# Rescheduling the last head's hand-over to the output projection: gate-phase weight split, recurrence tail, low-part split, and the matmul insert positions of units 4 to 6

A Trainium2 kernel in raw Bass, reviewed for correctness before it was run.

## The reference

~~~python
import jax, jax.numpy as jnp
from jax import lax
import numpy as np
D_MODEL = 2048
BATCH = 1
SEQ = 512
DEPTH = 1
DEC_BATCH = 8
DEC_SEQ = 1
PAST_LEN = 2048
PAGE_SIZE = 128
D_ATT = D_MODEL // 2
D_LRU = D_MODEL - D_ATT
HEAD_DIM = 128
N_ATT_HEADS = D_ATT // HEAD_DIM
N_LRU_BLOCKS = 8
LRU_BLOCK = D_LRU // N_LRU_BLOCKS
CONV_W = 4
LRU_C = 8.0
D_FF = 4 * D_MODEL
Q_BLOCK = 128
D_IN_COLS = 3 * D_ATT + N_ATT_HEADS + 2 * D_LRU
EPS = 1e-6
NEG_INF = -1e30
kernel_name = 'hymba_rglru_fox_decode_step'
def rms_norm(x, g):
    xf = x.astype(jnp.float32)
    y = xf * lax.rsqrt(jnp.mean(xf * xf, axis=-1, keepdims=True) + EPS)
    return (y * g.astype(jnp.float32)).astype(x.dtype)
def causal_conv(x, buf, w, b):
    T = x.shape[1]
    xp = jnp.concatenate([buf.astype(x.dtype), x], axis=1)
    out = b
    for j in range(CONV_W):
        out = out + w[j] * xp[:, j:j + T]
    return out.astype(x.dtype), xp[:, T:]
def rg_lru(x, h0, wa, ba, wx, bx, lam):
    B, T, _ = x.shape
    xb = x.reshape(B, T, N_LRU_BLOCKS, LRU_BLOCK)
    r = jax.nn.sigmoid((jnp.einsum('btnc,ncd->btnd', xb, wa).reshape(B, T, D_LRU) + ba).astype(jnp.float32))
    i = jax.nn.sigmoid((jnp.einsum('btnc,ncd->btnd', xb, wx).reshape(B, T, D_LRU) + bx).astype(jnp.float32))
    log_a = -LRU_C * r * jax.nn.softplus(-lam.astype(jnp.float32))
    a = jnp.exp(log_a)
    b_in = jnp.sqrt(-jnp.expm1(2.0 * log_a)) * i * x.astype(jnp.float32)
    def step(h, ab):
        a_t, b_t = ab
        h = a_t * h + b_t
        return h, h
    h_T, hs = lax.scan(step, h0.astype(jnp.float32), (a.swapaxes(0, 1), b_in.swapaxes(0, 1)))
    return hs.swapaxes(0, 1).astype(x.dtype), h_T.astype(x.dtype)
def fox_block(q_blk, q_pos, Fq, k_all, v_all, Fk, k_pos):
    s = jnp.einsum('bqhd,bkhd->bhqk', q_blk.astype(jnp.float32), k_all.astype(jnp.float32)) * (HEAD_DIM ** -0.5)
    s = s + (Fq.transpose(0, 2, 1)[:, :, :, None] - Fk.transpose(0, 2, 1)[:, :, None, :])
    mask = k_pos[None, :] <= q_pos[:, None]
    s = jnp.where(mask[None, None], s, NEG_INF)
    p = jax.nn.softmax(s, axis=-1)
    return jnp.einsum('bhqk,bkhd->bqhd', p, v_all.astype(jnp.float32))
def forgetting_attention(q, k_all, v_all, logf_all, n_past):
    B, Tq = q.shape[0], q.shape[1]
    Tk = k_all.shape[1]
    F = jnp.cumsum(logf_all.astype(jnp.float32), axis=1)
    Fq = F[:, n_past:]
    k_pos = jnp.arange(Tk)
    q_pos = n_past + jnp.arange(Tq)
    qb = Q_BLOCK if Tq % Q_BLOCK == 0 else Tq
    nb = Tq // qb
    qs = q.reshape(B, nb, qb, N_ATT_HEADS, HEAD_DIM).swapaxes(0, 1)
    Fqs = Fq.reshape(B, nb, qb, N_ATT_HEADS).swapaxes(0, 1)
    qps = q_pos.reshape(nb, qb)
    out = lax.map(lambda a: fox_block(a[0], a[2], a[1], k_all, v_all, F, k_pos), (qs, Fqs, qps))
    return out.swapaxes(0, 1).reshape(B, Tq, D_ATT).astype(q.dtype)
def hybrid_layer(x, past_k, past_v, past_logf, conv_buf, h0,
                 g_mix, w_in, b_f, w_conv, b_conv, w_gate_a, b_gate_a, w_gate_x, b_gate_x,
                 lru_lambda, g_att_out, g_lru_out, w_out, g_ffn, w_up, w_down):
    B, T, _ = x.shape
    xn = rms_norm(x, g_mix)
    z = jnp.einsum('btd,dc->btc', xn, w_in)
    cuts = [D_ATT, 2 * D_ATT, 3 * D_ATT, 3 * D_ATT + N_ATT_HEADS, 3 * D_ATT + N_ATT_HEADS + D_LRU]
    q, k, v, f_logit, xl, gl = jnp.split(z, cuts, axis=-1)
    q = q.reshape(B, T, N_ATT_HEADS, HEAD_DIM)
    k = k.reshape(B, T, N_ATT_HEADS, HEAD_DIM)
    v = v.reshape(B, T, N_ATT_HEADS, HEAD_DIM)
    logf = jax.nn.log_sigmoid((f_logit + b_f).astype(jnp.float32)).astype(x.dtype)
    if past_k is None:
        n_past = 0
        k_all, v_all, logf_all = k, v, logf
    else:
        n_past = past_k.shape[1]
        k_all = jnp.concatenate([past_k.astype(k.dtype), k], axis=1)
        v_all = jnp.concatenate([past_v.astype(v.dtype), v], axis=1)
        logf_all = jnp.concatenate([past_logf.astype(logf.dtype), logf], axis=1)
    att = forgetting_attention(q, k_all, v_all, logf_all, n_past)
    xc, new_buf = causal_conv(xl, conv_buf, w_conv, b_conv)
    hs, h_T = rg_lru(xc, h0, w_gate_a, b_gate_a, w_gate_x, b_gate_x, lru_lambda)
    lru = jax.nn.gelu(gl) * hs
    mix = jnp.concatenate([rms_norm(att, g_att_out), rms_norm(lru, g_lru_out)], axis=-1)
    x = x + jnp.einsum('btc,cd->btd', mix, w_out)
    hf = jnp.einsum('btd,df->btf', rms_norm(x, g_ffn), w_up)
    x = x + jnp.einsum('btf,fd->btd', jnp.square(jax.nn.relu(hf)), w_down)
    return x, k, v, logf, new_buf, h_T
def setup_inputs(seed: int = 0) -> dict:
    key = jax.random.key(seed)
    ks = jax.random.split(key, 32)
    n_pages = PAST_LEN // PAGE_SIZE
    n_used = DEC_BATCH * n_pages
    n_pool = (n_used * 5) // 4
    f32 = jnp.float32
    def nrm(k, shape, scale):
        return jax.random.normal(k, shape, f32) * scale
    x_prompt = nrm(ks[0], (BATCH, SEQ, D_MODEL), 1.0)
    x_sample = nrm(ks[1], (DEC_BATCH, DEC_SEQ, D_MODEL), 1.0)
    cache_k = nrm(ks[2], (DEPTH, n_pool, PAGE_SIZE, N_ATT_HEADS, HEAD_DIM), 1.0)
    cache_v = nrm(ks[3], (DEPTH, n_pool, PAGE_SIZE, N_ATT_HEADS, HEAD_DIM), 1.0)
    cache_logf = jax.nn.log_sigmoid(3.0 + nrm(ks[4], (DEPTH, n_pool, PAGE_SIZE, N_ATT_HEADS), 0.5))
    state_conv = nrm(ks[5], (DEPTH, DEC_BATCH, CONV_W - 1, D_LRU), 1.0)
    state_h = nrm(ks[6], (DEPTH, DEC_BATCH, D_LRU), 0.5)
    page_table = jax.random.permutation(ks[7], n_pool)[:n_used].reshape(DEC_BATCH, n_pages).astype(jnp.int32)
    g_mix = 1.0 + nrm(ks[8], (DEPTH, D_MODEL), 0.02)
    w_in = nrm(ks[9], (DEPTH, D_MODEL, D_IN_COLS), D_MODEL ** -0.5)
    b_f = 3.0 + nrm(ks[10], (DEPTH, N_ATT_HEADS), 0.3)
    w_conv = nrm(ks[11], (DEPTH, CONV_W, D_LRU), CONV_W ** -0.5)
    b_conv = nrm(ks[12], (DEPTH, D_LRU), 0.02)
    w_gate_a = nrm(ks[13], (DEPTH, N_LRU_BLOCKS, LRU_BLOCK, LRU_BLOCK), LRU_BLOCK ** -0.5)
    b_gate_a = nrm(ks[14], (DEPTH, D_LRU), 0.02)
    w_gate_x = nrm(ks[15], (DEPTH, N_LRU_BLOCKS, LRU_BLOCK, LRU_BLOCK), LRU_BLOCK ** -0.5)
    b_gate_x = nrm(ks[16], (DEPTH, D_LRU), 0.02)
    a_c = jax.random.uniform(ks[17], (DEPTH, D_LRU), f32, 0.9, 0.999)
    s = a_c ** (1.0 / LRU_C)
    lru_lambda = jnp.log(s) - jnp.log1p(-s)
    g_att_out = 1.0 + nrm(ks[18], (DEPTH, D_ATT), 0.02)
    g_lru_out = 1.0 + nrm(ks[19], (DEPTH, D_LRU), 0.02)
    w_out = nrm(ks[20], (DEPTH, D_ATT + D_LRU, D_MODEL), (D_ATT + D_LRU) ** -0.5)
    g_ffn = 1.0 + nrm(ks[21], (DEPTH, D_MODEL), 0.02)
    w_up = nrm(ks[22], (DEPTH, D_MODEL, D_FF), D_MODEL ** -0.5)
    w_down = nrm(ks[23], (DEPTH, D_FF, D_MODEL), D_FF ** -0.5)
    g_final = 1.0 + nrm(ks[24], (D_MODEL,), 0.02)
    return {'x_prompt': x_prompt, 'x_sample': x_sample, 'cache_k': cache_k, 'cache_v': cache_v,
            'cache_logf': cache_logf, 'state_conv': state_conv, 'state_h': state_h,
            'page_table': page_table, 'g_mix': g_mix, 'w_in': w_in, 'b_f': b_f,
            'w_conv': w_conv, 'b_conv': b_conv, 'w_gate_a': w_gate_a, 'b_gate_a': b_gate_a,
            'w_gate_x': w_gate_x, 'b_gate_x': b_gate_x, 'lru_lambda': lru_lambda,
            'g_att_out': g_att_out, 'g_lru_out': g_lru_out, 'w_out': w_out, 'g_ffn': g_ffn,
            'w_up': w_up, 'w_down': w_down, 'g_final': g_final}
def reference(x_prompt, x_sample, cache_k, cache_v, cache_logf, state_conv, state_h, page_table,
              g_mix, w_in, b_f, w_conv, b_conv, w_gate_a, b_gate_a, w_gate_x, b_gate_x,
              lru_lambda, g_att_out, g_lru_out, w_out, g_ffn, w_up, w_down, g_final):
    n_pages = page_table.shape[1]
    past_len = n_pages * cache_k.shape[2]
    xp, xs = x_prompt, x_sample
    pk, pv, pf, pc, ph = [], [], [], [], []
    sk, sv, sf, sc, sh = [], [], [], [], []
    for l in range(DEPTH):
        w = (g_mix[l], w_in[l], b_f[l], w_conv[l], b_conv[l], w_gate_a[l], b_gate_a[l],
             w_gate_x[l], b_gate_x[l], lru_lambda[l], g_att_out[l], g_lru_out[l], w_out[l],
             g_ffn[l], w_up[l], w_down[l])
        zero_buf = jnp.zeros((xp.shape[0], CONV_W - 1, D_LRU), xp.dtype)
        zero_h = jnp.zeros((xp.shape[0], D_LRU), xp.dtype)
        xp, k1, v1, f1, c1, h1 = hybrid_layer(xp, None, None, None, zero_buf, zero_h, *w)
        dec_b = xs.shape[0]
        past_k = cache_k[l][page_table].reshape(dec_b, past_len, N_ATT_HEADS, HEAD_DIM)
        past_v = cache_v[l][page_table].reshape(dec_b, past_len, N_ATT_HEADS, HEAD_DIM)
        past_f = cache_logf[l][page_table].reshape(dec_b, past_len, N_ATT_HEADS)
        xs, k2, v2, f2, c2, h2 = hybrid_layer(xs, past_k, past_v, past_f, state_conv[l], state_h[l], *w)
        pk.append(k1); pv.append(v1); pf.append(f1); pc.append(c1); ph.append(h1)
        sk.append(k2); sv.append(v2); sf.append(f2); sc.append(c2); sh.append(h2)
    y_prompt = rms_norm(xp, g_final)
    y_sample = rms_norm(xs, g_final)
    return (y_prompt, y_sample,
            jnp.stack(pk), jnp.stack(pv), jnp.stack(pf), jnp.stack(pc), jnp.stack(ph),
            jnp.stack(sk), jnp.stack(sv), jnp.stack(sf), jnp.stack(sc), jnp.stack(sh))
_drawn_inputs = setup_inputs
def setup_inputs(seed=0):
    import zlib
    import numpy as np
    out = dict(_drawn_inputs(seed))
    spreads = {}
    factors = {'b_gate_a': 8.0,
     'b_gate_x': 7.28,
     'g_att_out': 5.419,
     'g_lru_out': 5.305,
     'g_ffn': 3.652,
     'g_final': 2.783}
    for name, (base, spread) in spreads.items():
        noise = np.random.default_rng([zlib.crc32(name.encode()), seed]).standard_normal(out[name].shape)
        drawn = base * np.exp(spread * noise) if base else spread * noise
        out[name] = __import__('jax').numpy.asarray(drawn.astype(out[name].dtype))
    for name, factor in factors.items():
        out[name] = (out[name] * factor).astype(out[name].dtype)
    return out
~~~

## The kernel before

This version passed the check below.

Parts that the change does not touch are left out, as marked.

~~~python
from contextlib import ExitStack
import concourse.bass as bass
from concourse import mybir
F32 = mybir.dt.float32
F32R = mybir.dt.float32r
I32 = mybir.dt.int32
U32 = mybir.dt.uint32
ALU = mybir.AluOpType
ACT = mybir.ActivationFunctionType
AX = mybir.AxisListType
P = 128
EPS = 1e-6
NEG = -1e30
LRU_C = 8.0
def hymba_step(nc, x_prompt, x_sample, cache_k, cache_v, cache_logf, state_conv, state_h, page_table,
               g_mix, w_in, b_f, w_conv, b_conv, w_gate_a, b_gate_a, w_gate_x, b_gate_x, lru_lambda,
               g_att_out, g_lru_out, w_out, g_ffn, w_up, w_down, g_final,
               y_prompt, y_sample, new_k_p, new_v_p, new_f_p, new_conv_p, new_h_p,
               new_k_s, new_v_s, new_f_s, new_conv_s, new_h_s):
    SEQ, D = x_prompt.shape[1], x_prompt.shape[2]
    NB = x_sample.shape[0]
    T = SEQ + NB
    HT = T // 2
    HB = SEQ - HT
    KD = D // P
    NH, HD = cache_k.shape[3], cache_k.shape[4]
    DA = NH * HD
    NL = (D - DA) // P
    NPG = page_table.shape[1]
    FF = w_up.shape[2]
    CW = w_conv.shape[1]
    TT = SEQ // P
    SCALE = float(HD) ** -0.5
    CH = 8
    CF = 4
    NC = FF // P // CF
    NKS, NVS = 4, 4
    NHH = NH // 2
    VQ = P // NHH
# ... lines 40 to 46 left out
    COL_F, COL_X, COL_G = 3 * DA, 3 * DA + NH, 3 * DA + NH + NL * P
    U_Q, U_L = 0, NH
    U_O = U_L + 4 * NH
    U_F = U_O + KD
    U_A = U_O + CH
    T_F = U_O + 2 * KD
    KB = KD // 2
    PROD = 7
    UPS, DOWNS = PROD * CF // 2, KD // 2
    OPS = UPS + DOWNS
    SLOT = tuple(i % 3 for i in range(UPS)) + (2, 0, 1, 2, 1, 0, 1, 2)
    NB_RAW = 6
    BLOCKS = ((2, 1, 0, 3), (0, 4, 5, 2))
    DOWN_BLOCK = (3, 1, 2, 0, 2, 1, 0, 3)
    LOADS = tuple(b[r] for b in BLOCKS for r in (0, 2, 1, 3, 0)) + DOWN_BLOCK
    PER_CHUNK = [LOADS.count(b) for b in range(NB_RAW)]
    PER_DOWN = [DOWN_BLOCK.count(b) for b in range(NB_RAW)]
    R_CONV, R_BCONV = 0, CW * NL
    R_BA, R_BX, R_LAM = R_BCONV + NL, R_BCONV + 2 * NL, R_BCONV + 3 * NL
    R_GATT, R_GLRU = R_LAM + NL, R_LAM + 2 * NL
    R_GMIX = R_GLRU + NL
    R_GFFN, R_GFIN = R_GMIX + KD, R_GMIX + 2 * KD
    assert R_GFIN + KD == P
    xT_spill = nc.dram_tensor("xT_spill", [P, KD, T], F32, kind="Internal").ap()
    with ExitStack() as ctx:
        def sb(name, shape, dt=F32, scope=ctx):
            return scope.enter_context(nc.sbuf_tensor(name, shape, dt))
        def sem(name):
            return ctx.enter_context(nc.semaphore(name))
        PS = ctx.enter_context(nc.psum_tensor("PS", [P, 8, 512], F32))
        row_scope = ExitStack()
        sb("A_heads", [P, KD - 2, T], scope=row_scope)
        QROW = sb("QROW", [P, T], F32R, row_scope)
        FROW = sb("FROW", [P, T], F32R, row_scope)
        row_scope.close()
        A = sb("A", [P, KD, T])
        RAW = sb("RAW", [P, 2, 2048])
# ... lines 84 to 88 left out
        TMP = [TMP0, TMP1]
        tmp_scope.close()
        WH = [sb(f"WH{s}", [P, 2048], F32R) for s in (1, 0)][::-1]
        WL = [sb(f"WL{s}", [P, 2048], F32R) for s in (1, 0)][::-1]
# ... lines 93 to 95 left out
        PRM = sb("PRM", [P, P])
        first_scope, mix_scope, ffn_scope, x_scope = ExitStack(), ExitStack(), ExitStack(), ExitStack()
        XH = sb("XH", [P, KD, T], F32R, x_scope)
        XLF = sb("XLF", [P, KD, T], scope=tmp_scope)
        tmp_scope.close()
        XL = sb("XL", [P, KD, T], F32R, x_scope)
        loop_scope = ExitStack()
        PGT = sb("PGT", [1, NB * NPG], I32, loop_scope)
        SUF = sb("SUF", [P, NH, NB, NPG], scope=loop_scope)
        maskneg = sb("maskneg", [P, P], F32R, loop_scope)
        SEL = sb("SEL", [P, 2, NH], scope=loop_scope)
        SELQ = sb("SELQ", [P, 2], F32R, loop_scope)
        SELF = sb("SELF", [P, 1], F32R, loop_scope)
        FT = sb("FT", [P, TT, NH], scope=loop_scope)
        LS = sb("LS", [P, TT + 2, NH], scope=loop_scope)
        CPOS = sb("CPOS", [P, NL], scope=loop_scope)
        CNEG = sb("CNEG", [P, NL], scope=loop_scope)
        H0 = sb("H0", [P, NL, NB], scope=loop_scope)
        CST = sb("CST", [P, NL, NB * (CW - 1)], scope=loop_scope)
        XT = sb("XT", [P, TT, D], scope=first_scope)
        XS = sb("XS", [NB, D], scope=first_scope)
        PRW = sb("PRW", [P, P], scope=first_scope)
        XN0 = sb("XN0", [P, 2, T], scope=first_scope)
        RS0 = sb("RS0", [P, T], scope=first_scope)
        DG = sb("DG", [P, TT, P], scope=first_scope)
        DGS = sb("DGS", [NB, NB], scope=first_scope)
        MS0 = sb("MS0", [P, TT + 1], scope=first_scope)
        RK0 = sb("RK0", [P, TT + 1], scope=first_scope)
        FW = sb("FW", [P, KD, NH], scope=first_scope)
        FG = sb("FG", [P, KD, NH], scope=first_scope)
        BF = sb("BF", [P, 1], scope=first_scope)
        first_scope.close()
        LG = sb("LG", [P, P, NH], scope=first_scope)
        LT = sb("LT", [P, NH, P], scope=first_scope)
        MT = sb("MT", [P, NH, P], scope=first_scope)
        SHW = sb("SHW", [NB, NL * P], scope=first_scope)
        SCW = sb("SCW", [NB * (CW - 1), NL * P], scope=first_scope)
        YH = sb("YH", [P, T], scope=first_scope)
        FOLD = sb("FOLD", [P, NH], scope=first_scope)
        IDX = sb("IDX", [P, 1], U32, first_scope)
        TOT = sb("TOT", [P, NH], scope=first_scope)
# ... lines 137 to 139 left out
        YF = sb("YF", [P, TT + 2, NH], scope=first_scope)
        Z0, Z1, Z2 = (sb(f"Z{n}", [P, TT + 2, NH], scope=first_scope) for n in range(3))
        first_scope.close()
        KR = sb("KR", [P, NKS, NH * HD], scope=mix_scope)
        VR = sb("VR", [P, NVS, NH * HD], scope=mix_scope)
        PP = sb("PP", [P, NH, NPG], scope=mix_scope)
        VOS = sb("VOS", [P, 2, HD], scope=mix_scope)
        DEN = sb("DEN", [P, NH, NB], scope=mix_scope)
        PVS = sb("PVS", [P, NH, NB], scope=mix_scope)
        QB = sb("QB", [P, NH * HD], scope=mix_scope)
        GW = sb("GW", [P, 2, P], scope=mix_scope)
# ... lines 151 to 154 left out
        PR = sb("PR", [P, 1280], scope=mix_scope)
        vT = PR[:, 0:SEQ]
        FLAST = sb("FLAST", [P, SEQ], F32R, tmp_scope)
        tmp_scope.close()
        PT = sb("PT", [P, 1280], scope=mix_scope)
        XC = sb("XC", [P, T], scope=mix_scope)
        XW = sb("XW", [P, CW - 1 + SEQ + NB * CW], scope=mix_scope)
        SC = sb("SC", [P, NH, NPG], scope=mix_scope)
        SHF = sb("SHF", [P, NH, NPG], scope=mix_scope)
        KS = sb("KS", [P, NH, NB], scope=mix_scope)
        VS = sb("VS", [P, NH, NB], scope=mix_scope)
        MX = sb("MX", [P, NH, NB], scope=mix_scope)
        M8 = sb("M8", [P, NH], scope=mix_scope)
        MR = sb("MR", [NH, 1], scope=mix_scope)
        MD = sb("MD", [NH, NH], scope=mix_scope)
        NM = sb("NM", [P, TT], scope=mix_scope)
        NMS = sb("NMS", [P, TT], scope=mix_scope)
        SUMS = sb("SUMS", [P, TT], scope=mix_scope)
        RSUM = sb("RSUM", [P, TT], scope=mix_scope)
        HALL = sb("HALL", [P, 1 + NB, NL], scope=mix_scope)
        CVALL = sb("CVALL", [P, (1 + NB) * (CW - 1), NL], scope=mix_scope)
# ... lines 176 to 178 left out
        SSL, SSA, RSL, RSA, NMEAN, TA, TB = (kr[:, n * T:(n + 1) * T] for n in range(7))
        NSQ = [XW[:, 0:T], XC[:, 0:T]]
        NXR = 3
        XR = [vr[:, 2 * NH * HD + n * T:2 * NH * HD + (n + 1) * T] for n in range(NXR)]
        QS, MG, MQ = (QB[:, 512 + 64 * n:576 + 64 * n].rearrange("p (h b) -> p h b", h=NH) for n in range(3))
        KROW, VROW = VR[0:NB, 0, :], VR[0:NB, 1, :]
        TXF = sb("TXF", [P, 6, KB * HT], scope=ffn_scope)
        HHF = sb("HHF", [P, CF, T], scope=ffn_scope)
        HF = sb("HF", [P, CF, T], scope=ffn_scope)
        ffn_scope.close()
        TX = sb("TX", [P, 6, KB * HT], F32R, ffn_scope)
        HH = sb("HH", [P, CF, T], F32R, ffn_scope)
        HL = sb("HL", [P, CF, T], F32R, ffn_scope)
        RS = sb("RS", [P, T], scope=ffn_scope)
        MS = sb("MS", [P, TT + 1], scope=ffn_scope)
        RK = sb("RK", [P, TT + 1], scope=ffn_scope)
        ffn_scope.close()
        TH = [TX[:, 2 * n, :].rearrange("p (k t) -> p k t", k=KB) for n in range(3)]
        TL = [TX[:, 2 * n + 1, :].rearrange("p (k t) -> p k t", k=KB) for n in range(3)]
        TF = [TXF[:, 2 * n + 1, :].rearrange("p (k t) -> p k t", k=KB) for n in range(3)]
        B12 = TXF[:, 4, :].rearrange("p (k t) -> p k t", k=KB)
        tx = TXF[:, :, :].rearrange("p n f -> p (n f)")
        SQ, GA = (tx[:, n * T:(n + 2) * T].rearrange("p (s t) -> p s t", s=2) for n in (0, 3))
        ACC = tx[:, 2 * T:3 * T]
        hf = HF[:, :, :]
        RING_H, RING_L = ([W[0][:, 1024:2048], W[1][:, 0:1024], W[0][:, 0:1024]] for W in (WH, WL))
        RB = [RAW[:, 1 - b // 2, 1024 * (b % 2):1024 * (b % 2 + 1)] for b in range(4)] + [t[:, :] for t in TMP]
        x_scope.close()
        YT = sb("YT", [P, TT, D])
        YS = sb("YS", [NB, D])
# ... lines 209 to 271 left out
        OUT_ORDER = [out_tile(u, m) for u in range(NH) for m in range(2)]
# ... lines 273 to 317 left out
        QUARTERS = ((0, 0), (1, 1), (0, 1), (1, 0))
# ... lines 319 to 322 left out
        S_AT = [(4, 0), (4, 128), (5, 0), (6, 0)]
        P_AT = [0, 128, 384, 768]
        PT_BANK = [(4, 0), (5, 0), (6, 0), (6, 256)]
        PT_AT = [0, 512, 896, 1152]
        VALUES_AT = {(1, 21): 0, (2, 21): 4, (3, 21): 8}
        OLDER_AT = {(0, 21): 12}
        MT_PS, MAX_PS = PS[0:NH, 6, P:2 * P], PS[:, 6, 2 * P:2 * P + NH]
        MT_LAST, MAX_LAST = PS[0:NH, 4, 3 * P:4 * P], PS[:, 5, 3 * P:3 * P + NH]
        VO = PS[:, 7, 0:2 * HD]
        VO_COLS = PS[:, 7, 2 * HD:2 * HD + NH]
# ... lines 333 to 336 left out
        def _(sp):
# ... lines 338 to 387 left out
            def step(i, head, prev, nxt, older=True):
                def values(h, pages):
                    for b in pages:
                        value_page(h, b, not older)
# ... lines 392 to 508 left out
        def _(pool):
# ... lines 510 to 537 left out
            def square_sum(n):
# ... lines 539 to 542 left out
                pool.tensor_tensor(dst[:, 0:w], dst[:, 0:w], NSQ[n % 2][:, 0:w], ALU.add).then_inc(nsq_used, 1)
            def step(i, first, last):
                for m in range(NPG // 2):
                    def loads():
# ... lines 547 to 596 left out
        def _(act):
            def split_hi(n, half, tiles=None, peeled=False):
                slot, w = at(n, half)
                act.wait_ge(raw_full[slot], 32 * (w + 1))
                if not peeled:
                    act.wait_ge(tile_done, 2 * w + slot - 1 if tiles is None else tiles)
                nc.scalar.activation(WH[slot][:, :], RAW[:, slot, :], ACT.Copy).then_inc(hi_done, 1)
            def tile_wait(n, half):
# ... lines 605 to 620 left out
            def lru_tile(u, m):
                k = out_tile(u, m)
                slot = tile_wait(U_O + 2 * u + m, 0)
                act.wait_ge(xl_ready, KD + (k + NH) % KD + 1)
                act.wait_ge(nsq_ready, (k + NH) % KD + 1)
# ... lines 626 to 700 left out
            act.wait_ge(state_ready, 2)
            def gates(h, next_hi, broadcast_query):
                act.wait_ge(gates_ps, h + 1)
                ba, bx = PRM[:, one(R_BA + h)], PRM[:, one(R_BX + h)]
# ... lines 705 to 746 left out
            def step(i, head, prev, older=True, final=False):
# ... lines 748 to 757 left out
                if prev:
                    gates(i - 1, next_hi, broadcast_query)
                else:
                    next_hi()
# ... lines 762 to 809 left out
                    if final:
                        act.wait_ge(xn_freed, 1)
                        act.wait_ge(lru_done, i)
                        for h in range(NL - 1):
                            head_hi(NH + h)
                    slot = tile_wait(U_L + 3, 2 * i)
                    nc.scalar.activation(PT[:, T:2 * T].rearrange("p (a t) -> p a t", a=2), pair_view(slot),
                                         ACT.Gelu_apprx_tanh).then_inc(tile_out[slot], 1)
            step(0, True, False, False)
            step(1, True, True, False)
            with act.Fori(2, NH - 1) as i:
                step(i, True, True)
            step(NH - 1, True, True, final=True)
            def out_hi(u):
                split_hi(U_O + u, 0, U_O + max(2 * (u - 1), 0))
            gates(NH - 1, lambda: out_hi(1), lambda: None)
            act.wait_ge(lru_done, NL)
            head_hi(KD - 1)
            head_square(0)
            head_square(1)
            lru_out(0)
            out_hi(2)
            values_out(NB - 2)
            head_square(2)
            head_square(3)
            values_in_place(NB - 2)
            lru_tile(1, 0)
            probabilities(NB - 1)
            softmax(NH - 1)
            lru_tile(1, 1)
            out_hi(3)
            transposed(NH - 1)
            head_square(4)
            head_square(5)
            attended(NH - 1)
            lru_out(2)
            out_hi(4)
            head_square(6)
            head_square(7)
# ... lines 849 to 852 left out
            lru_out(3)
            out_hi(5)
            for k in range(4, NH):
                head_hi(k)
                head_square(NH + k)
            lru_out(4)
            out_hi(6)
            act.wait_ge(merge_sub, 1)
            nc.scalar.activation(merge_e[:, :], merge_e[:, :], ACT.Exp).then_inc(merge_exp, 1)
            values_out(NB - 1)
            values_in_place(NB - 1)
            lru_out(5)
            out_hi(7)
            root(1, RSL, 4, NL)
            act.wait_ge(merged, 1)
            nc.scalar.activation(XH[:, 0:NH, SEQ:T], MG, ACT.Copy).then_inc(sample_hi, 1)
            root(2, RSA, 6, NH)
            lru_out(6)
            out_hi(8)
            act.wait_ge(tail_t, 1)
            nc.scalar.activation(KROW.rearrange("p (a n) -> p a n", a=2), PS[0:NB, 4:6, :], ACT.Copy)
            nc.scalar.activation(VROW.rearrange("p (a n) -> p a n", a=2), PS[0:NB, 6:8, :], ACT.Copy).then_inc(tail_ready, 1)
            lru_out(7)
            out_hi(9)
            def square_out(k):
                act.wait_ge(d_out[0], KD // 2 * (NC - 1) + k + 1)
# ... lines 879 to 883 left out
            for u in range(CH):
                if u < CH - 1:
                    out_hi(CH + u + 2)
                for a in (2 * u, 2 * u + 1):
                    act.wait_ge(x_final, a + 1)
# ... lines 889 to 1001 left out
        def _(dve):
            V = nc.vector
            def split_lo(n, half):
                slot, w = at(n, half)
                dve.wait_ge(hi_done, 2 * w + slot + 1)
# ... lines 1007 to 1049 left out
            V.tensor_tensor(DG[:, :, :], ident[:, :].unsqueeze(1).to_broadcast([P, TT, P]),
                            RK0[:, 0:TT].unsqueeze(2).to_broadcast([P, TT, P]), ALU.mult)
            V.tensor_scalar(DGS[:, :], ident[0:NB, 0:NB], RK0[0:NB, TT:TT + 1], None, ALU.mult).then_inc(dg_ready, 1)
            split_lo(0, 0)
            dve.wait_ge(rs0_ready, 1)
# ... lines 1055 to 1086 left out
            dve.wait_ge(expneg_ready, 1)
            V.tensor_scalar(Z0[:, :, :], Z1[:, :, :], 2.0, None, ALU.add)
            dve.drain()
            V.reciprocal(Z0[:, :, :], Z0[:, :, :])
# ... lines 1091 to 1094 left out
            dve.drain()
            V.tensor_scalar(Z2[:, :, :], Z0[:, :, :], 2.0 / 17, None, ALU.mult)
            for n in range(15, 1, -2):
                dve.drain()
# ... lines 1099 to 1103 left out
            dve.drain()
            V.tensor_scalar(CPOS[:, :], LS[:, TT + 1, :], -LRU_C, None, ALU.mult)
            V.tensor_scalar(CNEG[:, :], LS[:, TT + 1, :], LRU_C, None, ALU.mult).then_inc(logf_ready, 1)
            dve.wait_ge(state_t, 1)
            V.tensor_copy(H0[:, :, :], PS[:, 7, 0:NL * NB].rearrange("p (n b) -> p n b", n=NL)).then_inc(state_ready, 1)
# ... lines 1109 to 1117 left out
            V.memset(QROW[:, :].bitcast(F32), 0.0)
            V.memset(FROW[:, :].bitcast(F32), 0.0)
            V.memset(VO, 0.0).then_inc(vo_clear, 1)
            split_lo(U_Q + 4, 0)
            with dve.Fori(0, NH // 2 - 2) as j:
                for s in range(2):
                    split_lo(U_Q + 5 + s, j)
            dve.wait_ge(cum_ready, 3)
            V.memset(XW[:, 0:CW - 1], 0.0)
            dve.wait_ge(cum_ready, 5)
            V.tensor_tensor(QROW[VQ:VQ + NH, 0:SEQ], PS[VQ:VQ + NH, 4, :], QROW[VQ:VQ + NH, 0:SEQ].bitcast(F32), ALU.subtract)
            V.tensor_tensor(FROW[VQ:VQ + NH, 0:SEQ], PS[VQ:VQ + NH, 6, :], FROW[VQ:VQ + NH, 0:SEQ].bitcast(F32),
                            ALU.subtract).then_inc(cum_ready, 1)
            def score(i, pages):
# ... lines 1132 to 1141 left out
            def recurrence(h, meanwhile, final=False, last=False):
                R, I, TH, U = PR[:, 0:T], PR[:, T:2 * T], PT[:, 0:T], XW[:, CW - 1:CW - 1 + T]
                dve.wait_ge(sig_done, h + 1)
                V.tensor_tensor(I, I, XC[:, :], ALU.mult)
                if last:
                    meanwhile()
                dve.wait_ge(decay_done, h + 1)
                V.tensor_tensor(U, R, R, ALU.mult)
                dve.drain()
                V.scalar_tensor_tensor(TH, U, 1.0, TH, ALU.add, ALU.mult).then_inc(ratio_ready, 1)
                if not last:
                    meanwhile()
                dve.wait_ge(root_done, h + 1)
                V.tensor_tensor(I, I, TH, ALU.mult)
                dve.drain()
                if last:
                    V.tensor_copy(FLAST[:, :], FROW[:, 0:SEQ].bitcast(F32))
                V.tensor_tensor_scan(XC[:, 0:SEQ], PR[:, 0:SEQ], PR[:, T:T + SEQ], 0.0, ALU.mult, ALU.add)
                V.tensor_tensor(XC[:, SEQ:T], PR[:, SEQ:T], H0[:, one(h), :].rearrange("p a b -> p (a b)"), ALU.mult)
                dve.drain()
                V.tensor_tensor(XC[:, SEQ:T], XC[:, SEQ:T], PR[:, T + SEQ:2 * T], ALU.add)
                dve.drain()
                dve.wait_ge(tile_out[at(U_L + 3, 0)[0]], at(U_L + 3, 2 * h)[1] + 1)
                if final:
                    dve.wait_ge(qb_ps, NB)
                if last:
                    dve.wait_ge(s_done, NH - 1)
                V.tensor_copy(HALL[:, :, one(h)].rearrange("p r a -> p (r a)"), XC[:, SEQ - 1:T])
                V.tensor_tensor(A[:, one(NH + h), :].rearrange("p a t -> p (a t)"), XC[:, :], PT[:, T:2 * T], ALU.mult)\
                    .then_inc(lru_done, 1)
            def conv(i):
                V.tensor_copy(XW[:, CW - 1 + SEQ:].rearrange("p (b j) -> p b j", j=CW)[:, :, 0:CW - 1],
                              CST[:, one(i), :].rearrange("p a (b j) -> p (a b) j", b=NB))
                dve.drain()
                dve.wait_ge(tile_out[at(U_L + 2, 0)[0]], at(U_L + 2, 2 * i)[1] + 1)
                tails = XW[:, CW - 1 + SEQ:].rearrange("p (b j) -> p b j", j=CW)
                for j in range(CW):
                    w = PRM[:, one(R_CONV + j * NL + i)]
                    for dst, src in ((XC[:, 0:SEQ], XW[:, j:j + SEQ]), (XC[:, SEQ:T], tails[:, :, j])):
                        if j == 0:
                            V.tensor_scalar(dst, src, w, PRM[:, one(R_BCONV + i)], ALU.mult, ALU.add)
                        else:
                            ins = V.scalar_tensor_tensor(dst, src, w, dst, ALU.mult, ALU.add)
                    dve.drain()
                V.tensor_copy(CVALL[:, 0:CW - 1, one(i)].rearrange("p r a -> p (r a)"), XW[:, SEQ:SEQ + CW - 1])
                V.tensor_copy(CVALL[:, CW - 1:, one(i)].rearrange("p (b j) a -> p b (j a)", b=NB), tails[:, :, 1:CW])\
                    .then_inc(conv_done, 1)
            def maximum(h, rows=MT_PS):
                dve.wait_ge(mt_ps, h + 1)
                V.tensor_reduce(MR[:, :], rows, AX.X, ALU.max)
                dve.drain()
                V.tensor_scalar(MD[:, :], ident[0:NH, 0:NH], MR[:, 0:1], None, ALU.mult).then_inc(md_ready, 1)
            def shift(h, top, first=False):
                if not first:
# ... lines 1196 to 1199 left out
            def step(i, head, prev, first=False, final=False):
                h = i - 1
                if head:
                    if not prev:
                        split_lo(U_L + 1, 0)
                    if prev:
                        V.tensor_copy(SELQ[:, :], SEL[:, :, i] if isinstance(i, int) else
                                      SEL[:, :, one(i)].rearrange("p n a -> p (n a)")).then_inc(qcol_ready, 1)
                if prev:
                    def meanwhile():
                        maximum(h)
                        split_lo(U_L + 1, 2 * i)
                        dve.wait_ge(max_ps, h + 1)
                        shift(h, MAX_PS, first)
# ... lines 1214 to 1218 left out
                if head:
                    score(i, range(2, 4))
                    split_lo(U_L + 2, 2 * i)
                if prev:
                    row_maxima(h)
# ... lines 1224 to 1236 left out
                if head:
                    if prev:
                        score(i, range(8, 10))
                    split_lo(U_L + 3, 2 * i)
                    if not prev:
                        score(i, range(8, 10))
                if head:
                    score(i, range(10, 12))
                if head:
# ... lines 1246 to 1248 left out
                    if final:
                        head_lo(NH)
                        head_lo(NH + 1)
                    split_lo(U_L + 4, 2 * i)
                    if not prev:
                        score(i, range(12, 14))
# ... lines 1255 to 1266 left out
            def row_maxima(h):
# ... lines 1268 to 1271 left out
                dve.drain()
                V.tensor_scalar(NMS[:, :], NM[:, :], SCALE, None, ALU.mult).then_inc(nm_ready, 1)
            def normalized(h):
                dve.wait_ge(exp_done, h + 1)
                V.reciprocal(RSUM[:, :], SUMS[:, :])
                dve.drain()
                for t in range(TT):
                    row = PR[:, P_AT[t]:P_AT[t] + (t + 1) * P]
                    ins = V.tensor_scalar(row, row, RSUM[:, t:t + 1], None, ALU.mult)
                ins.then_inc(p_norm, 1)
            step(0, True, False)
# ... lines 1283 to 1285 left out
            step(NH - 1, True, True, final=True)
            prod, lfd, SN, DR, MM = mrg[0:5]
            E1, E2 = mrg[5:7]
            tmp = mrg[7]
            def heads_between():
                for k in range(NH + 4, KD - 1):
                    head_lo(k)
            for k in range(NH + 2, NH + 4):
                head_lo(k)
            recurrence(NH - 1, heads_between, last=True)
            head_lo(KD - 1)
            split_lo(U_O + 1, 0)
            next_query(NH - 1)
            last_scores(NB - 1)
            maximum(NB - 1, MT_LAST)
            split_lo(U_O + 2, 0)
            dve.wait_ge(max_ps, NB)
            shift(NB - 1, MAX_LAST)
            row_maxima(NH - 1)
            denominators(NB - 1)
            normalized(NH - 1)
            split_lo(U_O + 3, 0)
            V.tensor_copy(QS, A[:, 0:NH, SEQ:T]).then_inc(queries_saved, 1)
            dve.drain()
            dve.wait_ge(k_out, 16 * NH)
            V.tensor_tensor(prod, QS, KS[:, :, :], ALU.mult)
            V.tensor_tensor(lfd[0:NB], LS[0:NB, TT, :].unsqueeze(2).to_broadcast([NB, NH, NB]),
                            ident[0:NB, 0:NB].unsqueeze(1).to_broadcast([NB, NH, NB]), ALU.mult)
            dve.drain()
            V.tensor_scalar(lfd[0:NB], lfd[0:NB], -1.0 / SCALE, None, ALU.mult).then_inc(merge_in, 1)
            split_lo(U_O + 4, 0)
            for k in range(4):
                head_lo(k)
            split_lo(U_O + 5, 0)
            for k in range(4, NH):
                head_lo(k)
# ... lines 1322 to 1325 left out
            dve.wait_ge(merge_ps, 1)
            V.tensor_scalar(SN, PS[:, 4, 0:NH * NB].rearrange("p (h b) -> p h b", h=NH), SCALE, None, ALU.mult)
            V.tensor_copy(DR, PS[:, 6, 0:NH * NB].rearrange("p (h b) -> p h b", h=NH)).then_inc(merge_in, 1)
            dve.drain()
# ... lines 1330 to 1332 left out
            V.tensor_tensor(E2, SN, MM, ALU.subtract).then_inc(merge_sub, 1)
            split_lo(U_O + 6, 0)
            dve.wait_ge(merge_exp, 1)
            dve.wait_ge(pvs_ready, NB)
# ... lines 1337 to 1350 left out
            V.tensor_reduce(SSA[:, SEQ:T], MQ.rearrange("p h b -> p b h"), AX.X, ALU.add).then_inc(sample_ss, 1)
            split_lo(U_O + 7, 0)
            inverse_root(1, RSL, NMEAN, 4, NL)
            dve.wait_ge(sample_hi, 1)
            V.tensor_tensor(XL[:, 0:NH, SEQ:T], MG, XH[:, 0:NH, SEQ:T].bitcast(F32), ALU.subtract).then_inc(sample_lo, 1)
            def scaled(*tiles):
                for a in tiles:
                    k = OUT_ORDER[a]
                    slot, w = at(U_O + a, 0)
                    dve.wait_ge(tile_out[slot], w + 1)
                    V.tensor_tensor(A[:, k, :], A[:, k, :], RSL, ALU.mult)
# ... lines 1362 to 1366 left out
            def add_heads(u):
                for m, tmp_t in enumerate((TA, TB)):
                    slot = tile_wait(U_O + KD + 2 * u + m, 0)
                    V.tensor_tensor(tmp_t.rearrange("p (c t) -> p c t", c=2), pair_view(slot), RSA.rearrange("p (c t) -> p c t", c=2),
                                    ALU.mult).then_inc(tile_out[slot], 1)
# ... lines 1372 to 1422 left out
            def quarter(j, m, s):
                return hf[:, 2 * j + m, half[s]]
            def scaled_quarter(j, q, src=None):
                m, s = QUARTERS[q]
                dst = quarter(j, m, s)
# ... lines 1428 to 1436 left out
            def up_pair(c, j):
# ... lines 1438 to 1472 left out
                quarter_lo(c, j, 1)
            def add_rows(c, d, m, pair=None):
                pair = (2 if d % 2 == 0 else 0) + m if pair is None else pair
                dve.wait_ge(down_done, KD * c + 2 * d + m + 1)
# ... lines 1477 to 1592 left out
            for j, cols in ((2, slice(0, D // 2)), (2, slice(D // 2, D)), (3, slice(0, D))):
                V.tensor_scalar(YT[:, j, cols], YT[:, j, cols], RK[:, j:j + 1], None, ALU.mult).then_inc(y_scaled[1], 1)
        @block.tensor
        def _(pe):
            mm = nc.tensor.matmul
            def products(xh, xl, wh, wl, dsts, kts, insert={}, first=True, last=True, ready=None):
                for n, k in enumerate(kts):
                    if ready and n in ready:
# ... lines 1601 to 1611 left out
                return ins
            def unit(n, half, tile, tile_half, insert={}, kts=range(KD), first=True, last=True, ready=None):
                slot, w = at(n, half)
                pair, tw = at(tile, tile_half)
# ... lines 1616 to 1625 left out
                return ins
            def out_products(u, m, kts, insert={}, ready=None):
                slot, _ = at(U_O + u, 0)
                pair, tw = at(U_O + 2 * u + m, 0)
# ... lines 1630 to 1636 left out
                if last:
                    ins.then_inc(tile_done, 1)
            def out_unit(u, insert={}):
                slot, w = at(U_O + u, 0)
                k0 = NH if u < CH else 0
                pe.wait_ge(lo_done, 2 * w + slot + 1)
                for m in range(2):
                    out_products(u, m, range(k0, k0 + NH), {n - 2 * NH * m: f for n, f in insert.items()})
            def unit_pair(n, kts, base, first=True, last=True, lag=6):
                for t in range(len(kts) + lag):
                    for m, i in ((n, t), (n + 1, t - lag)):
# ... lines 1648 to 1740 left out
            unit(U_L - 1, 0, U_L - 1, 0, {17: [first_rows]})
            def values(h, b0, pages):
                if b0 == 0:
                    pe.wait_ge(pp_ready, h + 1)
# ... lines 1745 to 1748 left out
                for b in range(b0, b0 + pages):
# ... lines 1750 to 1755 left out
                    ins.then_inc(v_used, 1)
            def value_cols(h):
                pe.wait_ge(vo_saved, h + 1)
                for half in range(2):
# ... lines 1760 to 1762 left out
            def other_rows():
# ... lines 1764 to 1766 left out
                ins.then_inc(cum_ready, 1)
            def scores(h, last=False):
                pe.wait_ge(qdf_ready, h + 1)
                for t in range(TT):
# ... lines 1771 to 1786 left out
            def attend(h):
# ... lines 1788 to 1792 left out
                ins.then_inc(att_ps, 1)
            def last_states():
                hr = (CW - 1) * NL * (NB + 1) // 2
                cv = CVALL[:, :, :].rearrange("p r n -> p (r n)")
# ... lines 1797 to 1801 left out
                ins.then_inc(tail_h, 1)
            def merge_sums():
                pe.wait_ge(merge_in, 1)
                pe.wait_ge(att_ready, NH)
# ... lines 1806 to 1808 left out
                mm(PS[:, 6, 0:NH * NB], ones[:, :], DEN[:, :, :].rearrange("p h b -> p (h b)"), start=True, stop=True)\
                    .then_inc(merge_ps, 1)
            def lru_sums():
                pe.wait_ge(merge_in, 2)
                pe.wait_ge(tail_rows, 1)
                pe.wait_ge(nsq_used, NH + 1)
                norm_sums(SSL, 4)
            def att_sums():
                pe.wait_ge(nsq_used, 2 * NH + 1)
                pe.wait_ge(sample_ss, 1)
# ... lines 1819 to 1832 left out
            def step(i, head, prev, older=True, final=False):
# ... lines 1834 to 1874 left out
                if prev:
                    extra[0, 15] = lambda: max_rows(i)
                    extra[0, 21] = lambda: max_all(i)
                    extra[1, 5] = head_scores
                    extra[2, 15] = lambda: transpose_probs(i - 1)
                    extra[2, 27] = lambda: attend(i - 1)
                def places(q, n):
                    f = []
                    if prev and (q, n) in VALUES_AT:
                        f.append(lambda: values(i - 1, VALUES_AT[q, n], NVS))
                    if prev and older and (q, n) in OLDER_AT:
                        f.append(lambda: values(i - 2, OLDER_AT[q, n], NVS))
                    if (q, n) in extra:
                        f.append(extra[q, n])
                    return f
                for q in range(4):
                    insert = {n: places(q, n) for n in range(2 * KD)}
                    if final and q == 3:
                        unit(U_L + q, 2 * i, U_L + q, 2 * i, insert, kts=range(NH, KD), last=False).then_inc(xn_freed, 1)
                        for f in insert[KD - 1]:
                            f()
# ... lines 1896 to 1916 left out
            step(NH - 1, True, True, final=True)
            h, last_b = NH - 1, NB - 1
            slot, w = at(U_O, 0)
            pe.wait_ge(lo_done, 2 * w + slot + 1)
            for k in range(NH, KD):
                for m in range(2):
                    out_products(0, m, [k], ready={0: (xl_ready, KD + k - NH + 1)})
                if k == NH + 4:
                    values(last_b - 1, 12, 2)
            def head_scores():
                pe.wait_ge(shifted, NB)
                scores(h, last=True)
                value_cols(last_b - 1)
            out_unit(1, {3: [lambda: values(last_b - 1, 14, 2)], 7: [lambda: max_rows(NB, MT_LAST)], 11: [lambda: max_all(NB, MAX_LAST)],
                         14: [head_scores]})
            out_unit(2, {7: [lambda: transpose_probs(h)], 13: [lambda: values(last_b, 0, 2)], 19: [lambda: attend(h)],
                         27: [lambda: values(last_b, 2, 2)]})
            out_unit(3, {3: [lambda: values(last_b, 4, 2)], 11: [lambda: values(last_b, 6, 2)], 19: [lambda: values(last_b, 8, 2)],
                         27: [lambda: values(last_b, 10, 2)]})
            out_unit(4, {3: [lambda: values(last_b, 12, 2)], 11: [lambda: values(last_b, 14, 2)], 17: [last_states], 23: [merge_sums]})
            out_unit(5, {5: [lambda: value_cols(last_b)], 13: [lru_sums]})
            out_unit(6, {3: [att_sums]})
            out_unit(7, {13: [sample_rows]})
            pe.wait_ge(xl_ready, 2 * KD)
            pe.wait_ge(sample_lo, 1)
            for u in range(CH, 2 * CH):
                out_unit(u)
            def residual_sums():
                pe.wait_ge(acc_used, KD + 2)
                pe.wait_ge(ms_read, 2)
                for c in range(2):
                    ins = mm(PS[:, 4 + c, 0:HT], ones[:, :], ACC[:, c * HT:(c + 1) * HT], start=True, stop=True)
                ins.then_inc(ss_done, 1)
            for n in range(CF):
                if n == 0:
                    unit(U_F, 0, T_F, 0, {21: [residual_sums]}, kts=OUT_ORDER, ready={a: (xl_ready, 2 * KD + a + 1) for a in range(KD)})
                else:
                    unit(U_F + n, 0, T_F + n, 0)
            FIRST, SECOND = slice(0, HT), slice(HT, T)
            OPERAND = ((XH[:, 0:KB, FIRST], XL[:, 0:KB, FIRST]), (TH[0], TL[0]), (TH[1], TL[1]),
                       (XH[:, KB:KD, FIRST], XL[:, KB:KD, FIRST]), (XH[:, 0:KB, SECOND], XL[:, 0:KB, SECOND]),
                       (XH[:, KB:KD, SECOND], XL[:, KB:KD, SECOND]), (TH[2], TL[2]))
            BANK = (0, 1, 2, 0, 2, 1, 2)
# ... lines 1960 to 1994 left out
            def down_tile(c, d, m, pair, kts, rows={}):
                i = UPS + d
                wh, wl = RING_H[SLOT[i]], RING_L[SLOT[i]]
                return products(HH, HL, lambda k: wh[:, (2 * k + m) * P:(2 * k + m + 1) * P], lambda k: wl[:, (2 * k + m) * P:(2 * k + m + 1) * P],
                                [PS[:, 2 * pair + c2, 0:HT] for c2 in range(2)], kts, insert=rows, first=kts[0] == 0, last=kts[-1] == CF - 1)
            def hidden_wait(c, k):
                if isinstance(c, int) and c == 0:
# ... lines 2002 to 2067 left out
            for t in range(2, KD):
# ... lines 2069 to 2071 left out
                down_tile(c, t // 2, t % 2, t % 2, range(CF),
                          {2: [lambda: y_rows((t - 2) // 4, (t - 2) % 4)]}).then_inc(down_done, 1)
            def token_sums(src, first):
                for t in range(TT):
# ... lines 2076 to 2085 left out
_INS = ['x_prompt', 'x_sample', 'cache_k', 'cache_v', 'cache_logf', 'state_conv', 'state_h', 'page_table',
        'g_mix', 'w_in', 'b_f', 'w_conv', 'b_conv', 'w_gate_a', 'b_gate_a', 'w_gate_x', 'b_gate_x', 'lru_lambda',
        'g_att_out', 'g_lru_out', 'w_out', 'g_ffn', 'w_up', 'w_down', 'g_final']
def kernel(**inputs):
# ... lines 2090 to 2093 left out
    B, S, D = a['x_prompt'].shape
    NB, S1 = a['x_sample'].shape[:2]
    L, _, _, H, HD = a['cache_k'].shape
# ... lines 2097 to 2101 left out
    args = [nc.dram_tensor(f"in_{n}", a[n].shape, mybir.dt.from_np(a[n].dtype), kind="ExternalInput").ap() for n in _INS]
    args += [nc.dram_tensor(f"out_{i}", s, F32, kind="ExternalOutput").ap() for i, s in enumerate(outs)]
# ... lines 2104 to 2107 left out
~~~

## The change

The change shortens the critical path where the last LRU head ends and the output projection begins. ScalarE converts the weights of output unit 1 later in the last gate phase. VectorE publishes the last LRU tile before it saves the forget rows in `FLAST`, and does the last sample's max shift before splitting unit 2. On TensorE, the last value pages, state transposes and norm sums move to later or better-spaced positions in output units 4 to 6, so that the matmul stream stalls less on them.

~~~diff
--- before.py
+++ after.py
@@ -821,9 +821,9 @@
                 step(i, True, True)
             step(NH - 1, True, True, final=True)
             def out_hi(u):
                 split_hi(U_O + u, 0, U_O + max(2 * (u - 1), 0))
-            gates(NH - 1, lambda: out_hi(1), lambda: None)
+            gates(NH - 1, lambda: None, lambda: out_hi(1))
             act.wait_ge(lru_done, NL)
             head_hi(KD - 1)
             head_square(0)
             head_square(1)
@@ -1153,10 +1153,8 @@
                     meanwhile()
                 dve.wait_ge(root_done, h + 1)
                 V.tensor_tensor(I, I, TH, ALU.mult)
                 dve.drain()
-                if last:
-                    V.tensor_copy(FLAST[:, :], FROW[:, 0:SEQ].bitcast(F32))
                 V.tensor_tensor_scan(XC[:, 0:SEQ], PR[:, 0:SEQ], PR[:, T:T + SEQ], 0.0, ALU.mult, ALU.add)
                 V.tensor_tensor(XC[:, SEQ:T], PR[:, SEQ:T], H0[:, one(h), :].rearrange("p a b -> p (a b)"), ALU.mult)
                 dve.drain()
                 V.tensor_tensor(XC[:, SEQ:T], XC[:, SEQ:T], PR[:, T + SEQ:2 * T], ALU.add)
@@ -1168,8 +1166,10 @@
                     dve.wait_ge(s_done, NH - 1)
                 V.tensor_copy(HALL[:, :, one(h)].rearrange("p r a -> p (r a)"), XC[:, SEQ - 1:T])
                 V.tensor_tensor(A[:, one(NH + h), :].rearrange("p a t -> p (a t)"), XC[:, :], PT[:, T:2 * T], ALU.mult)\
                     .then_inc(lru_done, 1)
+                if last:
+                    V.tensor_copy(FLAST[:, :], FROW[:, 0:SEQ].bitcast(F32))
             def conv(i):
                 V.tensor_copy(XW[:, CW - 1 + SEQ:].rearrange("p (b j) -> p b j", j=CW)[:, :, 0:CW - 1],
                               CST[:, one(i), :].rearrange("p a (b j) -> p (a b) j", b=NB))
                 dve.drain()
@@ -1297,11 +1297,11 @@
             split_lo(U_O + 1, 0)
             next_query(NH - 1)
             last_scores(NB - 1)
             maximum(NB - 1, MT_LAST)
-            split_lo(U_O + 2, 0)
             dve.wait_ge(max_ps, NB)
             shift(NB - 1, MAX_LAST)
+            split_lo(U_O + 2, 0)
             row_maxima(NH - 1)
             denominators(NB - 1)
             normalized(NH - 1)
             split_lo(U_O + 3, 0)
@@ -1932,11 +1932,11 @@
             out_unit(2, {7: [lambda: transpose_probs(h)], 13: [lambda: values(last_b, 0, 2)], 19: [lambda: attend(h)],
                          27: [lambda: values(last_b, 2, 2)]})
             out_unit(3, {3: [lambda: values(last_b, 4, 2)], 11: [lambda: values(last_b, 6, 2)], 19: [lambda: values(last_b, 8, 2)],
                          27: [lambda: values(last_b, 10, 2)]})
-            out_unit(4, {3: [lambda: values(last_b, 12, 2)], 11: [lambda: values(last_b, 14, 2)], 17: [last_states], 23: [merge_sums]})
-            out_unit(5, {5: [lambda: value_cols(last_b)], 13: [lru_sums]})
-            out_unit(6, {3: [att_sums]})
+            out_unit(4, {7: [lambda: values(last_b, 12, 2)], 13: [last_states], 19: [lambda: values(last_b, 14, 2)], 25: [merge_sums]})
+            out_unit(5, {9: [lambda: value_cols(last_b)], 15: [lru_sums]})
+            out_unit(6, {7: [att_sums]})
             out_unit(7, {13: [sample_rows]})
             pe.wait_ge(xl_ready, 2 * KD)
             pe.wait_ge(sample_lo, 1)
             for u in range(CH, 2 * CH):
~~~

## The check

The check is the build for the chip, then a run in the instruction-level simulator with its race detector on. The run must end, and the outputs must be finite and agree with the reference within bounds. The ways it can end:

A. it passes
B. a data race: two accesses to the same memory (SBUF, PSUM or DRAM) that nothing orders, a PSUM bank conflict among them
C. a semaphore race: a wait that different increments can meet, or an increment or clear that is not ordered with a wait and can change what the wait sees
D. deadlock or hang: instructions wait on each other for ever, whether the build finds the cycle, the simulator stops, or the run times out
E. NaN or inf turns up in an output or on the way
F. wrong values: finite, but they differ from the reference by more than the check allows
G. a read of memory that was never written or still holds another tile's data, or an access out of bounds
H. the build refuses the kernel: no space, an operand or instruction that the hardware rules do not allow, or a check of the builder such as low-precision accumulation
I. the chip stops the program with an error

## The review, before the run

**`FLAST` copy against the last `A` tile (highest risk).** `A_heads` has shape `[P, KD - 2, T]` and is followed by `QROW` and `FROW`. The scope is then closed and `A = sb("A", [P, KD, T])` takes the same space. With KD = 16, `QROW` is `A[:, 14, :]` and `FROW` is `A[:, 15, :]`. Each row is 520 × 4 = 2080 bytes, a multiple of 32, so the tiles line up.

`recurrence(NH - 1, ..., last=True)` has h = 7 and writes `A[:, one(NH + h), :]`, which is `A[:, 15, :]`, the bytes of `FROW`. This is why `FLAST` exists, and why `if last: dve.wait_ge(s_done, NH - 1)` stands before that write: earlier heads' scores must finish with `FROW` first.

The old order copied `FROW` before the scan, and drains separated the copy from the overwrite. The new order writes `A[:, 15, :]` with `.then_inc(lru_done, 1)` and issues `V.tensor_copy(FLAST[:, :], FROW[:, 0:SEQ].bitcast(F32))` as the very next VectorE instruction.

Two things follow:
- It is a same-engine read-after-write over 512 columns with no `dve.drain()` and no semaphore wait between. The Trainium skill's VectorE page says program order and the pipeline flush do not make such a read safe. The visible code drains or waits at every other dependent VectorE pair, for example before the scan and between `MR` and `MD`. That suggests the race detector demands it.
- Even if ordered, the copy would hold the gated LRU output instead of the forget rows. Head 7's prompt scores would lose their forgetting term. The values stay finite, but `y_prompt` would be wrong.

**`FLAST` against its other neighbours.** `FLAST` overlays `PT[:, 0:512]`. `TH` is `PT[:, 0:520]`; its last read, `V.tensor_tensor(I, I, TH, ALU.mult)`, is followed by drains. The gelu tile at `PT[:, T:2 * T]` is disjoint. TensorE reaches the last scores only after `pe.wait_ge(shifted, NB)`. VectorE signals that after the drain inside `maximum`, so `FLAST` has landed by then. ScalarE's later `transposed(NH - 1)` follows TensorE's transposes, which follow the scores. These are safe.

**ScalarE `out_hi(1)`.** It waits for raw data and `tile_done` ≥ U_O + 0 = 40. VectorE needs its `hi_done` only at `split_lo(U_O + 1, 0)`, after the recurrence. The recurrence needs the gate signals, not unit 1. The order of `hi_done` increments is unchanged. No cycle was found.

**VectorE `split_lo(U_O + 2, 0)`.** Unit 1 on TensorE needs only unit 1's split to reach `max_all`. So `max_ps` ≥ NB can arrive before unit 2 is split, and `shift` now releases `head_scores` earlier. Unit 2 still waits for its own `lo_done`. Safe.

**TensorE insert positions.** `out_unit` maps positions to `n - 2 * NH * m`, so 0–15 belong to tile 0 and 16–31 to tile 1. New positions 7, 13, 19, 25 and 9 are interior. Position 15 for `lru_sums` is the last of tile 0. The final step runs `insert[KD - 1]` by hand after a unit of eight k tiles, which hints that `products` may skip its last position. If so, `lru_sums` never runs and an inverse root waits for ever. The body is not shown, so this stays a secondary doubt.

The page order 12, 14 is kept, with `last_states` now between them; `merge_sums` still follows both. `value_cols(last_b)` still follows all the values, and `lru_sums` still waits for `merge_in` ≥ 2 and `tail_rows`. No visible count changes.

**Build and numerics.** Shapes and dtypes are unchanged. No new operand form appears, and nothing newly reads unwritten memory.

The place that deserves the least trust is the moved `FLAST` copy. The detector should report the unordered pair before the outputs are compared. If it treats one engine's stream as ordered, wrong values follow.

Chances: A 3%, B 62%, C 2%, D 9%, E 1%, F 20%, G 1%, H 1%, I 1%.

Forecast: B

## The result

The version read memory that it had not written, or went out of bounds.

~~~text
RuntimeError: Attempt to read data for sbuf tensor FROW (id: 8) accessed memory that's potentially conflicting with
  - A (line 73, 
~~~

## The repair

A later version passed the same check. Against the failing version:

~~~diff
--- before.py
+++ after.py
@@ -1148,33 +1148,33 @@
                 dve.wait_ge(decay_done, h + 1)
                 V.tensor_tensor(U, R, R, ALU.mult)
                 dve.drain()
                 V.scalar_tensor_tensor(TH, U, 1.0, TH, ALU.add, ALU.mult).then_inc(ratio_ready, 1)
                 if not last:
                     meanwhile()
                 dve.wait_ge(root_done, h + 1)
                 V.tensor_tensor(I, I, TH, ALU.mult)
                 dve.drain()
+                if last:
+                    V.tensor_copy(FLAST[:, :], FROW[:, 0:SEQ].bitcast(F32))
                 V.tensor_tensor_scan(XC[:, 0:SEQ], PR[:, 0:SEQ], PR[:, T:T + SEQ], 0.0, ALU.mult, ALU.add)
                 V.tensor_tensor(XC[:, SEQ:T], PR[:, SEQ:T], H0[:, one(h), :].rearrange("p a b -> p (a b)"), ALU.mult)
                 dve.drain()
                 V.tensor_tensor(XC[:, SEQ:T], XC[:, SEQ:T], PR[:, T + SEQ:2 * T], ALU.add)
                 dve.drain()
                 dve.wait_ge(tile_out[at(U_L + 3, 0)[0]], at(U_L + 3, 2 * h)[1] + 1)
                 if final:
                     dve.wait_ge(qb_ps, NB)
                 if last:
                     dve.wait_ge(s_done, NH - 1)
                 V.tensor_copy(HALL[:, :, one(h)].rearrange("p r a -> p (r a)"), XC[:, SEQ - 1:T])
                 V.tensor_tensor(A[:, one(NH + h), :].rearrange("p a t -> p (a t)"), XC[:, :], PT[:, T:2 * T], ALU.mult)\
                     .then_inc(lru_done, 1)
-                if last:
-                    V.tensor_copy(FLAST[:, :], FROW[:, 0:SEQ].bitcast(F32))
             def conv(i):
                 V.tensor_copy(XW[:, CW - 1 + SEQ:].rearrange("p (b j) -> p b j", j=CW)[:, :, 0:CW - 1],
                               CST[:, one(i), :].rearrange("p a (b j) -> p (a b) j", b=NB))
                 dve.drain()
                 dve.wait_ge(tile_out[at(U_L + 2, 0)[0]], at(U_L + 2, 2 * i)[1] + 1)
                 tails = XW[:, CW - 1 + SEQ:].rearrange("p (b j) -> p b j", j=CW)
                 for j in range(CW):
                     w = PRM[:, one(R_CONV + j * NL + i)]
                     for dst, src in ((XC[:, 0:SEQ], XW[:, j:j + SEQ]), (XC[:, SEQ:T], tails[:, :, j])):
@@ -1928,19 +1928,19 @@
                 scores(h, last=True)
                 value_cols(last_b - 1)
             out_unit(1, {3: [lambda: values(last_b - 1, 14, 2)], 7: [lambda: max_rows(NB, MT_LAST)], 11: [lambda: max_all(NB, MAX_LAST)],
                          14: [head_scores]})
             out_unit(2, {7: [lambda: transpose_probs(h)], 13: [lambda: values(last_b, 0, 2)], 19: [lambda: attend(h)],
                          27: [lambda: values(last_b, 2, 2)]})
             out_unit(3, {3: [lambda: values(last_b, 4, 2)], 11: [lambda: values(last_b, 6, 2)], 19: [lambda: values(last_b, 8, 2)],
                          27: [lambda: values(last_b, 10, 2)]})
             out_unit(4, {7: [lambda: values(last_b, 12, 2)], 13: [last_states], 19: [lambda: values(last_b, 14, 2)], 25: [merge_sums]})
-            out_unit(5, {9: [lambda: value_cols(last_b)], 15: [lru_sums]})
+            out_unit(5, {9: [lambda: value_cols(last_b)], 17: [lru_sums]})
             out_unit(6, {7: [att_sums]})
             out_unit(7, {13: [sample_rows]})
             pe.wait_ge(xl_ready, 2 * KD)
             pe.wait_ge(sample_lo, 1)
             for u in range(CH, 2 * CH):
                 out_unit(u)
             def residual_sums():
                 pe.wait_ge(acc_used, KD + 2)
                 pe.wait_ge(ms_read, 2)
~~~

## Which parts matter

Each of these was run through the same check:

- only the part of the repair at lines 1157 to 1157 (from `V.tensor_tensor_scan(XC[:, 0:SEQ], PR[:, 0:SEQ], PR[:, T:T + SEQ], 0.0`) of the failing version: read memory that it had not written, or went out of bounds, as before
- only the part of the repair at lines 1170 to 1171 (from `if last:`) of the failing version: read memory that it had not written, or went out of bounds ("RuntimeError: Attempt to read data for sbuf tensor FLAST (id: 77) accessed memory that's potentially conflicting with /   - PT (line 73, ")
- only the part of the repair at lines 1937 to 1937 (from `out_unit(5, {9: [lambda: value_cols(last_b)], 15: [lru_sums]})`) of the failing version: read memory that it had not written, or went out of bounds, as before
- the repair without its part at lines 1157 to 1157 (from `V.tensor_tensor_scan(XC[:, 0:SEQ], PR[:, 0:SEQ], PR[:, T:T + SEQ], 0.0`) of the failing version: read memory that it had not written, or went out of bounds ("RuntimeError: Attempt to read data for sbuf tensor FLAST (id: 77) accessed memory that's potentially conflicting with /   - PT (line 73, ")
- the repair without its part at lines 1170 to 1171 (from `if last:`) of the failing version: read memory that it had not written, or went out of bounds, as before

## Why

**The fault.** With D = 2048, KD is 16, and with SEQ = 512 and NB = 8, T is 520. `A_heads` takes `[P, KD - 2, T]`, then come `QROW` and `FROW`, each `[P, T]`. After `row_scope.close()`, `A = sb("A", [P, KD, T])` takes the same space. So `FROW` is the same bytes as `A[:, 15, :]`.

`recurrence(NH - 1, heads_between, last=True)` runs with h = 7, so `A[:, one(NH + h), :]` is `A[:, 15, :]`. That multiply overwrites all of `FROW`. `FLAST` exists to keep the forget rows past this point. In the working order the copy stood before the scan, with two drains between it and the overwrite.

The change moved `V.tensor_copy(FLAST[:, :], FROW[:, 0:SEQ].bitcast(F32))` to just after the multiply. By then the bytes were last written through `A`. The simulator refuses this copy's read, since the bytes belong to another tensor. Hence the message: a read for `FROW` "accessed memory that's potentially conflicting with" `A`. The reported "line 73" does not tell the tensors apart, because the `PT` message below carries the same number; only the names do.

**What removes it.** Two parts of the repair work together: the copy goes back before `V.tensor_tensor_scan(XC[:, 0:SEQ], ...)`, and the late copy goes away. The runs show that both are needed.

- Early copy added, late copy kept: the same failure, since the late read of `FROW` still comes after the overwrite. The repair without its removal of the late copy also fails as before.
- Late copy removed, no early copy: the failure becomes a read of `FLAST` conflicting with `PT`. `FLAST` and `PT` start at one address, because `FLAST` lies in `tmp_scope`, which is closed before `PT` is allocated. With no copy, nothing visible writes `FLAST`, its bytes still belong to `PT`, and a later reader is refused. The reader is presumably `scores(h, last=True)`, whose body is not fully shown. The repair without the early copy gives the same `PT` message.

This is a cure and not a silencing. In the restored order the copy takes the real forget rows while they are in place. The drain before it follows `V.tensor_tensor(I, I, TH, ALU.mult)`, the last visible read of `TH`, which is `PT[:, 0:T]`. So `FLAST` also lands on bytes no longer needed.

**What has nothing to do with this message.** Moving `lru_sums` from 15 to 17 in unit 5, taken alone, leaves the failure as it was. The ScalarE move of `out_hi(1)`, the VectorE move of `split_lo(U_O + 2, 0)` and the new positions in units 4 and 6 all remain in the version that passes.

**What is not settled.** No run is shown of the two `FLAST` parts together with `lru_sums` left at 15. Position 15 is the last of the 16 places of unit 5's first tile. The final `step` calls `insert[KD - 1]` by hand after a unit of eight k tiles, so `products` may not serve its last place. Its body is left out, so whether the move to 17 is needed remains open. Nor is it shown whether the race detector would have objected to the undrained write and read; the ownership error came first.

## On a chip

Yes, by the code: the overwrite precedes the copy in VectorE's own stream, so `FLAST` would receive mostly gated LRU output instead of forget rows, and the last head's prompt scores, presumably its reader, would be finite but wrong, with nothing shown that would raise an error. The Trainium skill's VectorE page adds that a read directly after a write on that engine, with no wait, can see part of the data stale, so the exact mixture would be unreliable. No chip run is shown.

## The review in hindsight

The review found the fault. It worked out from KD = 16 that `FROW` is `A[:, 15, :]`, and it saw that the copy now follows the write to it. It chose another letter, B instead of G.

Its sentence "Even if ordered, the copy would hold the gated LRU output instead of the forget rows" was right. The step that went wrong is the conclusion "If it treats one engine's stream as ordered, wrong values follow." It assumed that an ordered read through the old name is accepted. `FROW` and `A` are separate `sb` tensors. Once the multiply has written those bytes through `A`, the simulator refuses a read through `FROW` as another tensor's data, and a drain would not change whose data the bytes hold.

The same miss shows in "nothing newly reads unwritten memory". That covers one half of G; the other half, a read of bytes that hold another tile's data, followed from the overlay and the instruction order, both already in the review. The case for B also rested on guessing from nearby drains that the detector "demands" one here.

The doubt over `lru_sums` at position 15 was reasonable: the repair moves that entry to 17, though no run shows that it had to.

## What to carry to other kernels

When a line that saves data is moved, list every tensor that shares the source's bytes and find the first write through the other name; the save must come before it, and be ordered before it. Where two separate `sb` tensors share memory, a read of the same bytes through the old name after a write through the new one finds another tensor's data; the simulator refused this kernel's `tensor_copy` for it, and a drain between them would not make it right. When the repair moves such a line back, check that the late copy is gone and that the early one is there: the runs show that either half alone still fails.
